# A change to a kernel

A Trainium2 kernel in Tile. Each change is traced through the code before it is run; then its result is given, and at the end why.

## The inputs

From the reference program:

~~~python
D_MODEL = 1024
BATCH = 1
SEQ = 1024
DEPTH = 2
DEC_BATCH = 8
DEC_SEQ = 1
PAST_LEN = 8192
PAGE_SIZE = 128
D_MIX = D_MODEL
D_POOL = D_MIX // 4
POOL_WINDOWS = (2, 4, 8, 16)
POOL_GROUPS = len(POOL_WINDOWS)
POOL_CG = D_POOL // POOL_GROUPS
POOL_BUF = max(POOL_WINDOWS) - 1
HEAD_DIM = 64
D_ATTN = D_MIX // 2
N_HEADS = D_ATTN // HEAD_DIM
N_KV = max(1, N_HEADS // 4)
Q_PER_KV = N_HEADS // N_KV
D_KV = N_KV * HEAD_DIM
WINDOW = 128
BLOCK = 128
ROPE_THETA = 10000.0
QK_EPS = 1e-6
D_RWKV = D_MIX - D_POOL - D_ATTN
RWKV_HEAD = 64
RWKV_HEADS = D_RWKV // RWKV_HEAD
LORA_W = 32
LORA_A = 32
D_SHIFT = 3 * D_RWKV + LORA_W + LORA_A
GN_EPS = 64e-5
NORM_EPS = 1e-6
D_IN = 2 * D_POOL + 2 * D_ATTN + 2 * D_KV + D_SHIFT + D_RWKV
kernel_name = "hymba_pool_swa_rwkv7_step"
_drawn_inputs = setup_inputs
def setup_inputs(seed: int = 0) -> dict:
    key = jax.random.key(seed)
    ks = jax.random.split(key, 32)
    f = jnp.float32
    nrm = lambda kk, shape, sc: jax.random.normal(kk, shape, f) * sc
    uni = lambda kk, shape, lo, hi: jax.random.uniform(kk, shape, f, lo, hi)
    return {
        'x_prompt': nrm(ks[0], (BATCH, SEQ, D_MODEL), 1.0),
        'x_sample': nrm(ks[1], (DEC_BATCH, DEC_SEQ, D_MODEL), 1.0),
        'state_pool': nrm(ks[2], (DEPTH, DEC_BATCH, POOL_BUF, D_POOL), 1.0),
        'cache_swa_k': nrm(ks[3], (DEPTH, DEC_BATCH, WINDOW, N_KV, HEAD_DIM), 1.0),
        'cache_swa_v': nrm(ks[4], (DEPTH, DEC_BATCH, WINDOW, N_KV, HEAD_DIM), 1.0),
        'state_rwkv_shift': nrm(ks[5], (DEPTH, DEC_BATCH, D_SHIFT), 1.0),
        'state_rwkv_wkv': nrm(ks[6], (DEPTH, DEC_BATCH, RWKV_HEADS, RWKV_HEAD, RWKV_HEAD), 0.3),
        'norm_g': 1.0 + nrm(ks[7], (DEPTH, D_MODEL), 0.05),
        'w_in': nrm(ks[8], (DEPTH, D_MODEL, D_IN), D_MODEL ** -0.5),
        'w_out': nrm(ks[9], (DEPTH, D_MIX, D_MODEL), D_MIX ** -0.5),
        'pool_w': nrm(ks[10], (DEPTH, POOL_GROUPS, POOL_CG, POOL_CG), POOL_CG ** -0.5),
        'pool_scale': 1.0 + nrm(ks[11], (DEPTH, D_POOL), 0.1),
        'q_norm_g': 1.0 + nrm(ks[12], (DEPTH, HEAD_DIM), 0.05),
        'k_norm_g': 1.0 + nrm(ks[13], (DEPTH, HEAD_DIM), 0.05),
        'attn_sinks': nrm(ks[14], (DEPTH, N_HEADS), 0.5),
        'rwkv_mu': uni(ks[15], (DEPTH, D_SHIFT), 0.0, 1.0),
        'rwkv_w0': uni(ks[16], (DEPTH, D_RWKV), -5.0, 1.0),
        'rwkv_w_up': nrm(ks[17], (DEPTH, LORA_W, D_RWKV), 0.5 * LORA_W ** -0.5),
        'rwkv_a0': nrm(ks[18], (DEPTH, D_RWKV), 0.5),
        'rwkv_a_up': nrm(ks[19], (DEPTH, LORA_A, D_RWKV), 0.5 * LORA_A ** -0.5),
        'rwkv_k_k': 0.85 + nrm(ks[20], (DEPTH, D_RWKV), 0.05),
        'rwkv_k_a': 1.0 + nrm(ks[21], (DEPTH, D_RWKV), 0.05),
        'rwkv_r_k': nrm(ks[22], (DEPTH, D_RWKV), 0.1),
        'rwkv_ln_g': 1.0 + nrm(ks[23], (DEPTH, D_RWKV), 0.05),
        'rwkv_ln_b': nrm(ks[24], (DEPTH, D_RWKV), 0.02),
    }
def setup_inputs(seed=0):
    import zlib
    import numpy as np
    out = dict(_drawn_inputs(seed))
    spreads = {}
    factors = {'q_norm_g': 8.0, 'attn_sinks': 21.748, 'rwkv_ln_g': 2.802, 'rwkv_ln_b': 7.002}
    for name, (base, spread) in spreads.items():
        noise = np.random.default_rng([zlib.crc32(name.encode()), seed]).standard_normal(out[name].shape)
        drawn = base * np.exp(spread * noise) if base else spread * noise
        out[name] = __import__('jax').numpy.asarray(drawn.astype(out[name].dtype))
    for name, factor in factors.items():
        out[name] = (out[name] * factor).astype(out[name].dtype)
    return out
~~~

## The kernel

This version passes the check below. Parts that the changes do not touch are left out, as marked.

~~~python
# ... lines 1 to 5 stand in the diff
from concourse._compat import with_exitstack
F32 = mybir.dt.float32
F32R = mybir.dt.float32r
I32 = mybir.dt.int32
AF = mybir.ActivationFunctionType
ALU = mybir.AluOpType
AX = mybir.AxisListType
# ... lines 13 to 16 left out
HALF = 512
SPANS = [(0, 520), (520, 512)]
# ... lines 19 to 38 stand in the diff
C_ONE64 = 128
C_SEL = 256
C_GM = 384
C_MC = 512
C_MP = 640
C_SCAN = 768
# ... lines 45 to 51 stand in the diff
V_A0 = 17
V_KK = 19
# ... lines 54 to 68 left out
    + [("pg", 0), ("pg", 1), ("u", 0), ("u", 1)]
)
# ... lines 71 to 83 stand in the diff
            act_func_set_id=6,
            ins=[],
# ... lines 86 to 88 left out
    cst = sb.tile([128, C_END], F32, name="cst")
    vec = sb.tile([128, 2, V_END], F32, name="vec")
    D.dma_start(vec, I["vec"])
    ident = cst[:, C_ID:C_ID + 128]
# ... lines 93 to 96 left out
    small = sb.tile([128, 4], F32, name="small")
# ... lines 98 to 103 left out
    AR = sb.tile([128, 2, 8, 2, 2, 32], F32, name="AR")
    G.memset(AR.rearrange("p a c y e t -> p (a c y e t)"), 0.0)
    CA = pch.tile([128, 512], F32, name="CA")
    CB = pch.tile([128, 512], F32, name="CB")
    y0 = tc.dram_tile([8, 128, NT], F32, name="y0")
    def t5(name):
        return sb.tile([128, 528], F32, tag="t5", name=name, bufs=5)
    def xk(name):
        return sb.tile([128, 520], F32, tag="xk", name=name, bufs=3)
    def t2(name):
        return sb.tile([128, 256], F32, tag="t2", name=name, bufs=6)
    def accp(name):
        return pacc.tile([128, 512], F32, tag="acc", name=name)
    def attp(name):
        return patt.tile([128, 512], F32, tag="att", name=name)
    def rwp(name):
        return prw.tile([128, 512], F32, tag="rw", name=name)
    def tt(eng, out, a, b, op):
        eng.tensor_tensor(out=out, in0=a, in1=b, op=op)
    def act(out, in_, f, **kw):
        S.activation(out=out, in_=in_, func=f, **kw)
# ... lines 125 to 127 left out
    class Stream:
        def __init__(self):
            self.jobs = []
    class Job:
        def __init__(self, gen, at):
            self.gen, self.at, self.done = gen, at, False
    ch_s, rw_s, fin_s = Stream(), Stream(), Stream()
    at_s = (Stream(), Stream())
    streams = (ch_s, fin_s, rw_s) + at_s
    held = [False]
# ... lines 138 to 140 left out
        held[0] = True
    def drop():
        held[0] = False
    pe = [0.0, None]
    def placed(ins, cost):
        if pe[1] is not None:
            tc.add_manual_dep(
                ins.ins, pe[1].name,
                mybir.DependencyInfo(mybir.DependencyClass.NoSync, mybir.DependencyReason.DATA),
                reason="order of the streams",
# ... lines 151 to 156 stand in the diff
            n = max(64, 4 * n * lhsT.shape[0] // 128)
        placed(T.matmul(out=out, lhsT=lhsT, rhs=rhs, start=start, stop=stop, **kw), n)
    def transpose(out, in_, identity):
        placed(T.transpose(out=out, in_=in_, identity=identity), 2 * out.free_size())
    def spawn(stream, gen, delay=0.0):
        job = Job(gen, pe[0] + delay)
        stream.jobs.append(job)
# ... lines 164 to 174 stand in the diff
                step(st)
    def need(*jobs):
        for job in jobs:
            while not job.done:
                st = min((st for st in streams if st.jobs), key=lambda st: st.jobs[0].at)
                if DEBUG and st.jobs[0].at > pe[0]:
                    print("wait", round(pe[0], 1), round(st.jobs[0].at - pe[0], 2), job.gen.__name__, st.jobs[0].gen.__name__)
                pe[0] = max(pe[0], st.jobs[0].at)
                step(st)
    def wload_half(src, h):
        st = sb.tile([128, 4, 128], F32, tag="wst", name="wst", bufs=2)
        D.dma_start(st, src[:, 4 * h:4 * h + 4, :])
        hi = sb.tile([128, 4, 128], F32R, tag="wh", name="wh", bufs=3)
        S.copy(out=hi, in_=st)
        lo = sb.tile([128, 4, 128], F32R, tag="wl", name="wl", bufs=3)
        tt(G, lo, st, hi, ALU.subtract)
        return hi, lo
    warm_w = []
    def wload(src):
        if warm_w:
            w = list(warm_w)
            warm_w.clear()
            return w
# ... lines 198 to 203 stand in the diff
            for i, (a, b) in enumerate(((wh, xh), (wh, xl), (wl, xh))):
                mm(
# ... lines 206 to 212 stand in the diff
            sb.tile([128, 520], F32R, tag="hh", name="hh", bufs=10),
            sb.tile([128, 520], F32R, tag="hl", name="hl", bufs=10),
        )
    def make_h(l, H, ss):
        c0, n = SPANS[H]
        src = I["x"] if l == 0 else y0
        fresh = ss is None
        start = fresh and H == 0
        if fresh:
            ss = sb.tile([128, 520], F32, tag="ss", name="ss", bufs=2)
            s2 = ss if not start else t5("s2")
        out = []
        for k in range(8):
            g = vec[:, l, V_G + k:V_G + k + 1]
            x = (t5 if start and k in (2, 4, 5, 7) else xk)("xh")[:, :n]
            D.dma_start(x, src[k, :, c0:c0 + n])
# ... lines 229 to 235 stand in the diff
            if not fresh:
                continue
# ... lines 238 to 250 left out
        ps = psum("pn")
        mm(out=ps[:, :m], lhsT=all1, rhs=ss[:, o:o + m], start=True, stop=True)
# ... lines 253 to 255 left out
    def vc(l, i, rows=slice(0, 128)):
# ... lines 257 to 260 left out
        L = Layer()
        L.l = l
        vd = sb.tile([128, 10], F32, tag="vd", name="vd", bufs=2)
        V.tensor_scalar(out=vd[:, 0:4], in0=vec[:, l, V_W0:V_W0 + 4], scalar1=-1.0, scalar2=None, op0=ALU.mult)
# ... lines 265 to 267 left out
        V.tensor_scalar(out=vd[:, 6:8], in0=vec[:, l, V_KK:V_KK + 2], scalar1=1024.0, scalar2=None, op0=ALU.mult)
        V.tensor_scalar(out=vd[:, 8:9], in0=vec[:, l, V_QG:V_QG + 1], scalar1=0.125, scalar2=None, op0=ALU.mult)
        L.vd = vd
        L.zr = tc.dram_tile([3, 2, 128, SEQ], F32, name=f"zr{l}")
        L.zw = tc.dram_tile([64, SEQ], F32, name=f"zw{l}")
        L.zs = sb.tile([128, 7, 9], F32, tag="zs", name="zs")
        L.S = None
# ... lines 275 to 277 left out
    def rin_tile(L, H, xs, t):
# ... lines 279 to 282 left out
        ev = t5("ev")
        accs = [project(w, xs, o, m) for o, m in CHUNKS[H]]
# ... lines 285 to 291 stand in the diff
            D.dma_start(L.zw[:, cols], ev[:64, :HALF])
        else:
            D.dma_start(L.zr[i // 2, p, :, cols], ev[:, :HALF])
        if H == 0:
            G.tensor_copy(out=L.zs[:, i, 1:9], in_=ev[:, HALF:HALF + 8])
        else:
            G.tensor_copy(out=L.zs[:, i, 0:1], in_=ev[:, HALF - 1:HALF])
    def tanh_rows(xw, n):
        r = xw[0:32, :n]
        act(r, r, AF.Exp, scale=-2.0)
        V.tensor_scalar(out=r, in0=r, scalar1=BIG, scalar2=None, op0=ALU.min)
# ... lines 303 to 309 stand in the diff
        sq = tmp("sq")
        act(sq, xk_, AF.Square, scale=vc(l, V_KK + p))
        pk = psum[1]("kn")
# ... lines 313 to 319 stand in the diff
                out=ps[:, i * n:(i + 1) * n], lhsT=L.lw[:, i, p * 128:(p + 1) * 128], rhs=xw[:, :n],
                start=True, stop=True,
            )
        if small:
            sa = sb.tile([128, 2, 8], F32, tag="sas", name="sa")
        else:
            sa = sb.tile([128, 2, 256], F32, tag="sa", name="sa")
        act(sa[:, 0, :], ps[:, 0:n], AF.Exp, scale=-1.0, bias=vd[:, p:p + 1])
        act(sa[:, 1, :], ps[:, n:2 * n], AF.Exp, scale=-1.0, bias=vd[:, 2 + p:3 + p])
        V.tensor_scalar(out=sa, in0=sa, scalar1=BIG, scalar2=None, op0=ALU.min)
        act(sa, sa, AF.Ln, bias=1.0)
        act(sa, sa, AF.Exp, scale=-1.0)
        sig, a = sa[:, 0, :], sa[:, 1, :]
        act(rn, rn, AF.Ln, scale=LN2_20)
        act(rn, rn, AF.Exp, scale=-0.5)
        k2 = tmp("k2")
        V.tensor_scalar(
            out=k2, in0=a, scalar1=vc(l, V_KA + p), scalar2=vd[:, 4 + p:5 + p], op0=ALU.mult, op1=ALU.add
        )
        tt(V, k2, k2, xk_, ALU.mult)
        rk = tmp("rk")
        V.scalar_tensor_tensor(out=rk, in0=xr, scalar=vc(l, V_RK + p), in1=k2, op0=ALU.mult, op1=ALU.mult)
# ... lines 342 to 352 stand in the diff
        l = L.l
        t0 = 256 * g
        if g == 0:
            L.chained = -1
            L.lw = sb.tile([64, 2, 256], F32, tag="lw", name="lw")
            D.dma_start(L.lw, I["lora"][l])
        wal = sb.tile([64, 257], F32, tag="wal", name="wal")
        if g == 0:
            G.memset(wal[:, 0:1], 0.0)
            D.dma_start(wal[:, 1:257], L.zw[:, 0:256])
        else:
            D.dma_start(wal, L.zw[:, t0 - 1:t0 + 256])
        xw = sb.tile([64, 256], F32, tag="xw", name="xw")
        tt(G, xw, wal[:, 0:256], wal[:, 1:257], ALU.subtract)
# ... lines 367 to 370 left out
        R = Layer()
        R.bv = sb.tile([128, 2, 256], F32, tag="bv", name="bv", bufs=2)
        R.pc = sb.tile([128, 2, 8], F32, tag="pc", name="pc", bufs=2)
        xs = []
        for p in range(2):
# ... lines 376 to 379 left out
            else:
                D.dma_start(zl, L.zr[:, p, :, t0 - 1:t0 + 256].rearrange("i q c -> q i c"))
            x = sb.tile([128, 3, 256], F32, tag="xrkv", name="xrkv", bufs=2)
            tt(G, x, zl[:, :, 0:256], zl[:, :, 1:257], ALU.subtract)
            for i in range(3):
                V.scalar_tensor_tensor(
                    out=x[:, i, :], in0=x[:, i, :], scalar=vc(l, V_MU + 2 * i + p), in1=zl[:, i, 1:257],
# ... lines 387 to 401 stand in the diff
            )
            tt(G, sig, cs, sig, ALU.subtract)
            act(sig, sig, AF.Exp, scale=-CD)
            pin = t2("pin")
# ... lines 406 to 434 stand in the diff
                for p in range(2):
                    mm(
                        out=ps[64 * p:64 * p + 64, c, :],
                        lhsT=BK[:, p, 4 * b + c].rearrange("p x s -> p (x s)"),
                        rhs=AR[:, p, 4 * b + c].rearrange("p y e t -> p (y e t)"),
                        start=True, stop=True,
                    )
            tt(
# ... lines 443 to 459 stand in the diff
        G.tensor_copy(
            out=X.rearrange("p i t -> p (i t)")[:, 0:252].rearrange("p (i t) -> p i t", t=36)[:, :, 0:4],
            in_=cst[:, C_TI:C_TI + 4].unsqueeze(1).to_broadcast([128, 7, 4]),
        )
        G.tensor_copy(out=X[:, 7, 28:32], in_=cst[:, C_TI:C_TI + 4])
        for s in range(30, -1, -2):
# ... lines 466 to 468 left out
            tt(
                V, pr[:, :ni, :, :nr], X[:, i0:, s:].unsqueeze(2).to_broadcast([128, ni, 2, nr]),
# ... lines 471 to 497 stand in the diff
        UV, GG, BT, TT, pc = R.UV, R.GG, R.BT, R.TT, R.pc
        osb = sb.tile([128, 8, 64], F32, tag="osb", name="osb")
        if g == 0:
            s0 = sb.tile([128, 2, 64], F32, tag="S", name="S", bufs=2)
            G.memset(s0, 0.0)
            L.S = s0
        CE = (CA, CB)
# ... lines 505 to 519 left out
        for c in range(8):
            s0 = L.S
            Y = CA[:, 0:64]
            for p in range(2):
                rows = slice(64 * p + 32, 64 * p + 64)
                for e in range(2):
                    h = 2 * p + e
                    mm(
                        out=Y[32 * h:32 * h + 32], lhsT=GG[rows, c, 0, e, :], rhs=UV[rows, c, e, :],
                        start=True, stop=False, skip_group_check=True,
                    )
            for p in range(2):
                mm(
                    out=Y[64 * p:64 * p + 64], lhsT=AR[:, p, c, 0].rearrange("p e t -> p (e t)"), rhs=s0[:, p, :],
# ... lines 534 to 544 stand in the diff
                    mm(
                        out=CE[e][64 * p:64 * p + 32, 64:128],
# ... lines 547 to 558 stand in the diff
                    mm(
# ... lines 560 to 572 stand in the diff
        V.tensor_reduce(out=sm[:, 0:8], in_=osb, axis=AX.X, op=ALU.add)
        V.tensor_scalar(out=sm[:, 0:8], in0=sm[:, 0:8], scalar1=1.0 / 64, scalar2=None, op0=ALU.mult)
        tt(V, osb, osb, sm[:, 0:8].unsqueeze(2).to_broadcast([128, 8, 64]), ALU.subtract)
        sq = sb.tile([128, 8, 64], F32, tag="pr", name="gsq")
        act(sq, osb, AF.Square)
# ... lines 578 to 584 stand in the diff
                mm(
                    out=ps[64 * e:64 * e + 64, c].rearrange("p a t -> p (a t)"), lhsT=osb[:, c, :],
                    rhs=cst[:, C_SEL + 64 * e:C_SEL + 64 * e + 64], start=True, stop=True,
                )
        for p in range(2):
            o = ro[:, p, o0:o0 + 256]
# ... lines 591 to 597 left out
    def rwkv_sample(L, ro):
        l = L.l
        sh = sb.tile([128, 7, 8], F32, tag="sh", name="sh")
        D.dma_start(sh, I["shift"][l])
        cur = L.zs[:, :, 1:9]
        tt(V, sh, sh, cur, ALU.subtract)
        tt(V, sh, sh, vec[:, l, V_MU:V_MU + 7].unsqueeze(2).to_broadcast([128, 7, 8]), ALU.mult)
        tt(V, sh, sh, cur, ALU.add)
        xw = sh[0:64, 6, :]
        tanh_rows(xw, 8)
        tm = sb.tile([128, 8, 2, 8], F32, tag="tm", name="tm")
# ... lines 609 to 619 stand in the diff
            G.tensor_copy(out=tm[:, 4, p, :], in_=k2)
        yield from hold()
        eb = eye.unsqueeze(1).to_broadcast([128, 8, 64])
        o = sb.tile([128, 2, 8], F32, tag="so", name="so")
        for p in range(2):
            ss = sb.tile([128, 8, 64], F32, tag="pcur", name="ss")
            D.dma_start(ss, I["wkv"][l, :, p])
# ... lines 627 to 651 left out
        of = o.rearrange("p a b -> p (a b)")
        t = sb.tile([128, 2, 16], F32, tag="sg", name="sg")
        yield 2.0
        ps = attp("smean")
        mm(out=ps[:, :16], lhsT=one64, rhs=of, start=True, stop=True)
        V.scalar_tensor_tensor(out=of, in0=ps[:, :16], scalar=-1.0 / 64, in1=of, op0=ALU.mult, op1=ALU.add)
        act(t[:, 0, :], of, AF.Square)
        yield 1.5
        ps = attp("svar")
        mm(out=ps[:, :16], lhsT=one64, rhs=t[:, 0, :], start=True, stop=True)
        rsqrt_to(t[:, 1, :], ps[:, :16], 1.0 / 64, eps_g)
        tt(V, of, of, t[:, 1, :], ALU.mult)
        for p in range(2):
# ... lines 665 to 668 left out
            tt(V, o[:, p, :], o[:, p, :], tm[:, 0, p, :], ALU.add)
            d = ro[:, p, HALF:HALF + 8]
            tt(V, d, d, o[:, p, :], ALU.mult)
    def qk_tile(L, H, xs, t, dst, g):
        w = win(L.l, t)
        c0, n = SPANS[H]
        z = t5("z")[:, :n]
# ... lines 676 to 686 stand in the diff
                rsqrt_to(sq[:, o:o + m], ps[:, :m], 1.0 / 64, eps_n)
            V.scalar_tensor_tensor(out=z, in0=z, scalar=g, in1=sq, op0=ALU.mult, op1=ALU.mult)
            for b in range(4):
                D.dma_start(sq[32 * b:32 * b + 32], z[32 * (b ^ 1):32 * (b ^ 1) + 32])
            rope = sb.tile([128, 2, 520], F32, tag="rope", name="rope")
            D.dma_start(rope[:, :, :n], I["rope"][:, :, c0:c0 + n])
            tt(G, z, z, rope[:, 0, :n], ALU.mult)
            tt(V, sq, sq, rope[:, 1, :n], ALU.mult)
            dst(z, sq)
        return finish
    def k_dst(L, H):
        def put(z, sw):
# ... lines 699 to 701 left out
            if H == 0:
                L.knew = sb.tile([128, 8], F32, tag="knew", name="knew")
                tt(V, L.knew, z[:, HALF:], sw[:, HALF:], ALU.add)
            else:
                D.dma_start(O["k_p"][L.l], L.kT[:, SEQ - 128:SEQ])
        return put
    def v_tile(L, H, xs):
        w = win(L.l, ("av", 0))
# ... lines 710 to 719 stand in the diff
            for b in range(4):
                transpose(out=ps[:, b, :], in_=z[:, 128 * b:128 * b + 128], identity=ident)
            V.tensor_copy(out=L.vt[:, 4 * H:4 * H + 4, :], in_=ps)
            if H == 0:
                ps = accp("vts")
                transpose(out=ps[:8, :128], in_=z[:, HALF:HALF + 8], identity=ident)
                L.vsm = sb.tile([8, 128], F32, tag="vsm", name="vsm")
                V.tensor_copy(out=L.vsm, in_=ps[:8, :128])
            else:
                D.dma_start(O["v_p"][L.l], L.vt[:, 7, :])
# ... lines 730 to 733 left out
        V.tensor_reduce(out=mx, in_=s, axis=AX.X, op=ALU.max)
        tt(V, mx, mx, sink, ALU.max)
        tt(V, es, sink, mx, ALU.subtract)
        V.tensor_scalar(out=nm, in0=mx, scalar1=-1.0, scalar2=None, op0=ALU.mult)
# ... lines 738 to 741 left out
        V.reciprocal(out=su, in_=su)
        tt(V, s, s, su.unsqueeze(2).to_broadcast([rows, nh, 128]), ALU.mult)
    def attn_block(L, q, att, i, jp):
# ... lines 745 to 747 left out
        for e in range(2):
            if e:
                yield 0.5
            rows = slice(64 * e, 64 * e + 64)
            ps = attp("ps").rearrange("p (j b k) -> p j b k", j=2, b=2)
            lo = 1 if i == 0 else 0
# ... lines 754 to 760 left out
            V.copy_predicated(
                out=sm[:, e], mask=mask_p.bitcast(I32).unsqueeze(1).to_broadcast([128, 2, 128]), data=data
            )
        s4 = sm.rearrange("p e j k -> p (e j) k")
        sk = sb.tile([128, 4], F32, tag="sk", name="sk", bufs=2)
        G.tensor_copy(
            out=sk.rearrange("p (e j) -> p e j", e=2),
# ... lines 768 to 774 stand in the diff
            transpose(out=ps[:, h, :], in_=s4[:, h, :], identity=ident)
        pcur = sb.tile([128, 2, 256], F32, tag="pcur", name="pcur")
        tt(
            V, pcur.rearrange("p e (j q) -> p (e j) q", j=2), ps,
            mask_c.unsqueeze(1).to_broadcast([128, 4, 128]), ALU.mult,
        )
        if i:
            pprv = sb.tile([128, 2, 256], F32, tag="pprv", name="pprv")
            tt(
# ... lines 784 to 790 stand in the diff
            mm(out=po[rows, :256], lhsT=L.vt[:, i, rows], rhs=pcur[:, e, :], start=True, stop=(i == 0))
            if i:
                mm(out=po[rows, :256], lhsT=L.vt[:, i - 1, rows], rhs=pprv[:, e, :], start=False, stop=True)
# ... lines 794 to 798 left out
    def attn_sample(L, q, att):
        l = L.l
        yield from hold()
        kc = sb.tile([128, 8, 128], F32, tag="rope", name="kc")
        D.dma_start(kc[:, :, 0:127], I["kc"][l])
        V.tensor_copy(out=kc[:, :, 127:128], in_=L.knew.unsqueeze(2))
        D.dma_start(O["k_s"][l], kc)
        qp = sb.tile([128, 512], F32, tag="pcur", name="qp")
        G.memset(qp, 0.0)
        for e in range(2):
            rows = slice(64 * e, 64 * e + 64)
# ... lines 810 to 813 left out
        ps = attp("ps")
# ... lines 815 to 819 left out
        S.copy(out=s[:64, :128], in_=ps[:64, :128])
        softmax(s[:64, :128].unsqueeze(1), vec[:64, l, V_SKS:V_SKS + 1], 64, 1)
        yield 4.0
        ps = attp("pt")
        transpose(out=ps[:, :64], in_=s[:64, :128], identity=ident[:64, :64])
        pt = sb.tile([128, 64], F32, tag="pprv", name="pt")
        V.tensor_copy(out=pt, in_=ps[:, :64])
        vcs = sb.tile([128, 8, 128], F32, tag="rope", name="vcs")
# ... lines 828 to 831 left out
        ps = attp("po")
# ... lines 833 to 836 left out
        for e in range(2):
            rows = slice(64 * e, 64 * e + 64)
            for j in range(4):
                d = att[j][rows, HALF:HALF + 8]
                tt(V, d, ps[rows, 2 * j + e:2 * j + e + 57:8], d, ALU.mult)
        drop()
    def pool_tile(L, H, xs, i, po):
# ... lines 844 to 846 left out
        m0 = HALF
# ... lines 848 to 854 stand in the diff
                    tt(
                        V, L.pst[:, i, :, 15:16], acc[:, mv:m].unsqueeze(2),
                        xs[1][:, o + mv:o + m].unsqueeze(2), ALU.mult,
                    )
        LE = 16 + m0
        if H == 0:
            if i == 0:
                L.uh = sb.tile([128, 2, 16], F32, tag="uh", name="uh")
                L.pw = sb.tile([128, 2, 128], F32, tag="pw", name="pw")
                D.dma_start(L.pw, I["pool_w"][l])
            G.memset(u[:, 0:16], 0.0)
            G.tensor_copy(out=L.uh[:, i, :], in_=u[:, LE - 16:LE])
# ... lines 867 to 903 stand in the diff
                d = po[i][:, o:o + m]
                V.scalar_tensor_tensor(
                    out=d, in0=ps[:, :m], scalar=vc(l, V_PS + i), in1=d, op0=ALU.mult, op1=ALU.mult
                )
        return finish
    def gate_tile(L, H, xs, t, d):
        w = win(L.l, t)
        n = SPANS[H][1]
# ... lines 912 to 918 stand in the diff
        act(e, e, AF.Ln, bias=1.0)
        act(e, e, AF.Exp, scale=-1.0)
        tt(G, d[:, :n], d[:, :n], e, ALU.mult)
    fins = []
    def finish_later(gen):
        fins.append(spawn(fin_s, gen()))
# ... lines 925 to 927 left out
    def in_half(L, H, xs, first=None):
        l = L.l
        n = SPANS[H][1]
        jobs = []
# ... lines 932 to 936 left out
        ro = sb.tile([128, 2, 520], F32, tag="ro", name="ro", bufs=2)
# ... lines 938 to 966 left out
        if H == 0:
            L.pst = sb.tile([128, 2, 8, 16], F32, tag="pst", name="pst")
# ... lines 969 to 976 left out
        return po + att + [ro[:, 0, :], ro[:, 1, :]], jobs
    attn_jobs = []
    def need_all(jobs):
        while jobs:
            need(jobs.pop(0))
    def split_mix(H, mix):
        n = SPANS[H][1]
# ... lines 984 to 990 stand in the diff
        return out, None
    def out_half(l, H, ms):
# ... lines 993 to 996 left out
        ss = None if last else sb.tile([128, 520], F32, tag="ss", name="ss", bufs=2)
        for m in range(8):
            settle()
            w = wload(I["w_out"][l, m])
            xr = xk("xr")
# ... lines 1002 to 1008 stand in the diff
                if m == 0:
                    act(ss[:, :n], xr[:, :n], AF.Square)
                else:
                    sq = t5("sq")[:, :n]
                    act(sq, xr[:, :n], AF.Square)
                    tt(G, ss[:, :n], ss[:, :n], sq, ALU.add)
# ... lines 1015 to 1018 left out
    for _ in range(3):
        mm(out=wp, lhsT=wz[:, 0:128], rhs=wz, start=True, stop=True)
    xs = make_h(0, 0, None)
    L0 = open_layer(0)
    m00, j00 = in_half(L0, 0, xs, lambda: D.dma_start(cst, I["cst"]))
    xs = make_h(0, 1, None)
# ... lines 1025 to 1027 left out
    xs = make_h(1, 0, ss)
# ... lines 1029 to 1032 left out
    xs = make_h(1, 1, ss)
# ... lines 1034 to 1038 left out
def _consts():
# ... lines 1040 to 1050 left out
    for e in range(2):
        for y in range(2):
            t = np.arange(32)
# ... lines 1054 to 1059 stand in the diff
    for i in range(2):
        for half in range(2):
            w = (2, 4, 8, 16)[2 * i + half]
            rows = slice(64 * half, 64 * half + 64)
            c[rows, C_REC + 15 * i:C_REC + 15 * i + 15] = (
                np.float32(1.0) / np.minimum(np.arange(15) + 1, w).astype(np.float32)
# ... lines 1066 to 1072 left out
    cs, sn = np.cos(ang.astype(np.float64)), np.sin(ang.astype(np.float64))
    rope = np.stack([np.concatenate([cs] * 4), np.concatenate([-sn, sn, -sn, sn])], 1).astype(np.float32)
    return c, rope
def _layout(x):
    import numpy as np
    f = np.float32
    cst, rope = _consts()
# ... lines 1080 to 1098 left out
    rows = np.concatenate([r(256), 256 + hp, 768 + r(256)])
# ... lines 1100 to 1116 left out
    sk = x["attn_sinks"].reshape(2, 2, 4).transpose(0, 2, 1).reshape(2, 8)
# ... lines 1118 to 1128 left out
    sh = np.zeros((2, 128, 7, 8), f)
# ... lines 1130 to 1143 left out
def _unlayout(o):
# ... lines 1145 to 1147 left out
    ps = o["pool_s"][..., 1:].transpose(0, 3, 4, 2, 1).reshape(2, 8, 15, 256)
# ... lines 1149 to 1152 left out
    sh = np.concatenate(
# ... lines 1154 to 1161 left out
    return tuple(np.ascontiguousarray(a) for a in out)
# ... lines 1163 to 1171 left out
    I = {
        k: nc.dram_tensor(f"in_{k}_dram", v.shape, _mybir.dt.from_np(v.dtype), kind="ExternalInput").ap()
        for k, v in laid.items()
    }
# ... lines 1176 to 1182 left out
~~~

## The check

Each version is built for the chip and then run in the instruction-level simulator with its race detector on. The run must end, and the outputs must be finite and agree with the reference within bounds. A version can fail by a data race, a semaphore race, a deadlock, NaN or inf, wrong values, a read of memory that it has not written, or a refusal by the build. The simulator fills memory that was never written with NaN and refuses most reads of bytes that still belong to an earlier tile. Tile gives a tile its slot at its first write; tiles of one tag take their slots in the order in which the code first writes them, while other ready work may be reordered; a deadlock over slots is found when the kernel is built.

## Change 1, to the kernel above

~~~diff
--- before.py
+++ after.py
@@ -1,5 +1,5 @@
 import math
-from contextlib import ExitStack
+from contextlib import ExitStack, contextmanager
 import concourse.bass as bass
 import concourse.tile as tile
 from concourse import mybir
@@ -19,20 +19,11 @@
 CHUNKS = [[(0, 256), (256, 264)], [(0, 512)]]
 CD = math.exp(-0.5)
 BIG = 1.0e19
-LAT = 1.0
-HOP = 1.0
-W_DRAM = 6.0
-W_KN = 1.0
-W_MIX = 6.0
-W_TOK = 6.0
-W_GRAM = 3.0
-W_BT = 4.0
-W_TRI = 28.0
-W_GN = 8.0
-W_FIN = 1.0
-W_SM = 7.0
-W_PM = 1.5
-W_POOL = 5.0
+M0 = 0.3
+M1 = 1.0
+HOP = 0.0
+W_DRAM = 12.0
+W_LOAD = 3.0
 DEBUG = False
 LN2_20 = float(2.0 ** 20)
 C_ID = 0
@@ -45,7 +36,8 @@
 C_REC = 1024
 C_EYE = 1056
 C_TI = 1120
-C_END = 1124
+C_NM = 1124
+C_END = 1156
 V_G = 0
 V_MU = 8
 V_W0 = 15
@@ -71,13 +63,42 @@
 @with_exitstack
 def hybrid_step_kernel(ctx: ExitStack, tc: tile.TileContext, I, O):
     nc = tc.nc
-    V, S, G, T, D = nc.vector, nc.scalar, nc.gpsimd, nc.tensor, nc.sync
+    T, D = nc.tensor, nc.sync
+    clk = {}
+    seg = [0.0, False]
+    class Engine:
+        def __init__(self, eng, fixed, per):
+            self.eng, self.fixed, self.per = eng, fixed, per
+            clk[self] = 0.0
+        def __getattr__(self, name):
+            f = getattr(self.eng, name)
+            def call(*a, **kw):
+                out = kw["out"] if "out" in kw else a[0]
+                n = max([out.free_size()] + [kw[k].free_size() for k in ("in_", "in0") if k in kw])
+                cost = self.fixed + self.per * n
+                if seg[1]:
+                    clk[self] = max(clk[self], seg[0]) + cost
+                    seg[0] += cost + 0.2
+                else:
+                    seg[0] = clk[self] = max(clk[self], seg[0]) + cost
+                return f(*a, **kw)
+            return call
+    V = Engine(nc.vector, 0.07, 0.00104)
+    S = Engine(nc.scalar, 0.11, 0.00082)
+    G = Engine(nc.gpsimd, 0.16, 0.00208)
+    @contextmanager
+    def urgent():
+        was = seg[1]
+        seg[1] = True
+        with tc.high_priority():
+            yield
+        seg[1] = was
     sb = ctx.enter_context(tc.tile_pool(name="sb", bufs=1))
     pacc = ctx.enter_context(tc.tile_pool(name="pacc", bufs=3, space=PSUM))
     patt = ctx.enter_context(tc.tile_pool(name="patt", bufs=2, space=PSUM))
     prw = ctx.enter_context(tc.tile_pool(name="prw", bufs=1, space=PSUM))
     pch = ctx.enter_context(tc.tile_pool(name="pch", bufs=1, space=PSUM))
-    S.add_instruction(
+    nc.scalar.add_instruction(
         mybir.InstLoadActFuncSet(
             name=nc.get_next_instruction_name(),
             engine=mybir.EngineType.Activation,
@@ -151,6 +172,7 @@
             )
         pe[1] = ins.ins
         pe[0] += cost / 2400.0
+        seg[0] = max(seg[0], pe[0] + 0.1)
     def mm(out, lhsT, rhs, start=True, stop=True, **kw):
         n = out.free_size()
         if rhs.dtype == F32:
@@ -164,11 +186,15 @@
         return job
     def step(stream):
         job = stream.jobs[0]
+        was = seg[0]
+        at = seg[0] = pe[0]
         try:
-            job.at = pe[0] + LAT * next(job.gen)
+            job.at = next(job.gen)
+            job.at += max(at + M1 * (seg[0] - at) + M0, pe[0])
         except StopIteration:
             job.done = True
             stream.jobs.pop(0)
+        seg[0] = was
     def tick():
         for st in streams:
             while st.jobs and st.jobs[0].at <= pe[0]:
@@ -198,6 +224,7 @@
         return [wload_half(src, h) for h in range(2)]
     def project(w, xs, o, n):
         acc = accp("acc")
+        seg[0] = pe[0]
         for k in range(8):
             wh, wl = w[k // 4]
             xh, xl = xs[0][k]
@@ -206,7 +233,7 @@
                     out=acc[:, :n], lhsT=a[:, k % 4, :], rhs=b[:, o:o + n],
                     start=(k == 0 and i == 0), stop=(k == 7 and i == 2),
                 )
-            tick()
+                tick()
         return acc
     def split_pair():
         return (
@@ -229,7 +256,7 @@
             if start and k in (0, 2):
                 warm_w.append(wload_half(I["w_in"][l, 0], k // 2))
             hi, lo = split_pair()
-            with tc.high_priority():
+            with urgent():
                 act(hi[:, :n], x, AF.Copy, scale=g)
                 V.scalar_tensor_tensor(out=lo[:, :n], in0=x, scalar=g, in1=hi[:, :n], op0=ALU.mult, op1=ALU.subtract)
             out.append((hi, lo))
@@ -285,7 +312,7 @@
         for (o, m), acc in zip(CHUNKS[H], accs):
             if kind == "wa":
                 make_scale(xs[1], o, m, attp if L.l == 0 and H == 0 else accp)
-            with tc.high_priority():
+            with urgent():
                 scaled(xs, ev[:, o:o + m], acc, o, m)
         cols = slice(HALF * H, HALF * H + HALF)
         if kind == "wa":
@@ -303,7 +330,7 @@
         act(r, r, AF.Ln, bias=1.0)
         act(r, r, AF.Exp, scale=-1.0)
         V.tensor_scalar(out=r, in0=r, scalar1=2.0, scalar2=-1.0, op0=ALU.mult, op1=ALU.add)
-    def token_terms(L, psum, p, n, xr, xk_, xv, xw, bv, small, wait, out):
+    def token_terms(L, psum, p, n, xr, xk_, xw, small, out, before=None):
         l, vd = L.l, L.vd
         def tmp(name):
             return t2(name)[:, :n] if not small else sb.tile([128, 8], F32, tag="t2s", name=name, bufs=6)
@@ -313,7 +340,9 @@
         mm(out=pk[:, :n], lhsT=one64, rhs=sq, start=True, stop=True)
         rn = tmp("rn")
         V.tensor_scalar(out=rn, in0=pk[:, :n], scalar1=1.0e-24, scalar2=None, op0=ALU.max)
-        yield W_KN
+        yield 0.0
+        if before is not None:
+            before()
         ps = psum[0]("lora")
         for i in range(2):
             mm(
@@ -342,11 +371,10 @@
         kk = tmp("kk")
         V.scalar_tensor_tensor(out=kk, in0=xk_, scalar=vd[:, 6 + p:7 + p], in1=rn, op0=ALU.mult, op1=ALU.mult)
         tt(V, a, a, kk, ALU.mult)
-        yield wait
-        ps = psum[1]("bonus")
+        out.extend((sig, a, kk, k2, rk))
+    def bonus(ps, n, rk, xv, bv):
         mm(out=ps[:, :n], lhsT=one64, rhs=rk, start=True, stop=True)
         tt(V, bv, ps[:, :n], xv, ALU.mult)
-        out.extend((sig, a, kk, k2))
     def ch8(ap):
         return ap.rearrange("p (c t) -> p c t", t=32)
     def rwkv_prep(L, g, ro, jobs):
@@ -387,15 +415,8 @@
                     op0=ALU.mult, op1=ALU.add,
                 )
             xs.append(x)
-        yield W_MIX
-        for p in range(2):
-            x = xs[p]
-            terms = []
-            psum = (rwp, rwp) if p == 0 else (rwp, lambda name: CB)
-            yield from token_terms(
-                L, psum, p, 256, x[:, 0, :], x[:, 1, :], x[:, 2, :], xw, R.bv[:, p, :], False, W_TOK, terms
-            )
-            sig, kka, kk, k2 = terms
+        yield W_LOAD
+        def decays(p, sig):
             cs = t2("cs")
             V.tensor_tensor_scan(
                 out=cs, data0=cst[:, C_SCAN:C_SCAN + 256], data1=sig, initial=0.0, op0=ALU.mult, op1=ALU.add
@@ -406,29 +427,51 @@
             act(pin, cs, AF.Exp, scale=CD)
             act(cs, cs, AF.Exp, scale=-CD)
             S.copy(out=R.pc[:, p, :], in_=cs[:, 31:256:32])
-            if p == 0:
-                while g and L.chained < g - 1:
-                    yield 0.2
-                BK = sb.tile([128, 2, 8, 2, 32], F32, tag="f4", name="BK", bufs=3)
-                R.UV = UV = sb.tile([128, 8, 2, 64], F32, tag="f4", name="UV", bufs=3)
-                R.GG = GG = sb.tile([128, 8, 2, 2, 32], F32, tag="GG", name="GG")
-                R.BT = BT = sb.tile([128, 8, 128], F32, tag="BT", name="BT")
+            return cs, pin
+        def operands(p, sig, kka, kk, k2, cs, pin):
             tt(V, BK[:, p, :, 0, :], ch8(kka), ch8(pin), ALU.mult)
             tt(V, BK[:, p, :, 1, :], ch8(k2), ch8(pin), ALU.mult)
             for e in range(2):
                 rows = slice(64 * e, 64 * e + 64)
                 tt(V, AR[rows, p, :, 0, e, :], ch8(kk[rows]), ch8(sig[rows]), ALU.mult)
-                tt(V, AR[rows, p, :, 1, e, :], ch8(x[rows, 0, :]), ch8(cs[rows]), ALU.mult)
-            for b in range(2):
-                ps = (CA, CB)[b].rearrange("p (c v) -> p c v", c=4)
+                tt(V, AR[rows, p, :, 1, e, :], ch8(xs[p][rows, 0, :]), ch8(cs[rows]), ALU.mult)
+        def values(b):
+            ps = CA.rearrange("p (c v) -> p c v", c=4)
+            for p in range(2):
                 rows = slice(64 * p + 32, 64 * p + 64)
                 for c in range(4):
                     mm(
-                        out=ps[rows, c, :], lhsT=x[:, 2, (4 * b + c) * 32:(4 * b + c + 1) * 32], rhs=ident,
+                        out=ps[rows, c, :], lhsT=xs[p][:, 2, (4 * b + c) * 32:(4 * b + c + 1) * 32], rhs=ident,
                         start=True, stop=True,
                     )
+            for p in range(2):
+                rows = slice(64 * p + 32, 64 * p + 64)
                 S.copy(out=UV[rows, 4 * b:4 * b + 4].rearrange("p c e v -> p c (e v)"), in_=ps[rows])
-        yield W_GRAM
+        terms = []
+        yield from token_terms(L, (rwp, rwp), 0, 256, xs[0][:, 0, :], xs[0][:, 1, :], xw, False, terms)
+        sig, kka, kk, k2, rk = terms
+        cs, pin = decays(0, sig)
+        yield 0.0
+        while g and L.chained < g - 1:
+            yield 0.2
+        BK = sb.tile([128, 2, 8, 2, 32], F32, tag="f4", name="BK", bufs=3)
+        R.UV = UV = sb.tile([128, 8, 2, 64], F32, tag="f4", name="UV", bufs=3)
+        R.GG = GG = sb.tile([128, 8, 2, 2, 32], F32, tag="GG", name="GG")
+        R.BT = BT = sb.tile([128, 8, 128], F32, tag="BT", name="BT")
+        values(0)
+        def before():
+            operands(0, sig, kka, kk, k2, cs, pin)
+            bonus(CB, 256, rk, xs[0][:, 2, :], R.bv[:, 0, :])
+        terms = []
+        yield from token_terms(
+            L, (rwp, lambda name: CB), 1, 256, xs[1][:, 0, :], xs[1][:, 1, :], xw, False, terms, before
+        )
+        sig, kka, kk, k2, rk = terms
+        cs, pin = decays(1, sig)
+        operands(1, sig, kka, kk, k2, cs, pin)
+        yield 0.0
+        values(1)
+        yield 0.0
         for b in range(2):
             ps = (rwp("gram") if b == 0 else CA).rearrange("p (c v) -> p c v", c=4)
             for c in range(4):
@@ -443,17 +486,47 @@
                 V, GG[:, 4 * b:4 * b + 4].rearrange("p c y e t -> p c (y e t)"), ps,
                 cst[:, C_GM:C_GM + 128].unsqueeze(1).to_broadcast([128, 4, 128]), ALU.mult,
             )
-        nd = tc.dram_tile([4, 8, 32, 32], F32, name=f"nd{l}_{g}")
-        for p in range(2):
-            for e in range(2):
-                D.dma_start(nd[2 * p + e].rearrange("c s t -> s c t"), GG[64 * p:64 * p + 32, :, 0, e, :])
+        for c in range(8):
+            for p in range(2):
+                for e in range(2):
+                    rows, h = slice(64 * e, 64 * e + 64), 2 * p + e
+                    mm(
+                        out=CB[32 * h:32 * h + 32, 32 * c:32 * c + 32], lhsT=BK[rows, p, c, 0, :],
+                        rhs=AR[rows, p, c, 0, e, :], start=True, stop=True,
+                    )
+        bonus(rwp("bonus"), 256, rk, xs[1][:, 2, :], R.bv[:, 1, :])
+        ns = sb.tile([128, 8, 32], F32, tag="TT", name="ns")
+        tt(
+            V, ns, CB[:, 0:256].rearrange("p (c t) -> p c t", c=8),
+            cst[:, C_NM:C_NM + 32].unsqueeze(1).to_broadcast([128, 8, 32]), ALU.mult,
+        )
         N = sb.tile([128, 32, 32], F32, tag="f4", name="N", bufs=3)
         Nf = N.rearrange("p s t -> p (s t)")
-        D.dma_start(Nf, nd.rearrange("h c s t -> (h c) (s t)").unsqueeze(1).to_broadcast([32, 4, 1024]))
+        V.transpose(
+            out=N.rearrange("p s t -> p t s"),
+            in_=ns.rearrange("p c t -> p t c").unsqueeze(3).to_broadcast([128, 32, 8, 4]),
+        )
+        for p in range(2):
+            tt(
+                G, BK[:, p].rearrange("p c x s -> p c (x s)"), BK[:, p].rearrange("p c x s -> p c (x s)"),
+                R.pc[:, p, :].unsqueeze(2).to_broadcast([128, 8, 64]), ALU.mult,
+            )
+        yield 0.0
+        for b in range(2):
+            ps = (rwp("bkt") if b == 0 else CB).rearrange("p (c v) -> p c v", c=4)
+            for c in range(4):
+                for p in range(2):
+                    mm(
+                        out=ps[64 * p:64 * p + 64, c, :],
+                        lhsT=BK[:, p, 4 * b + c].rearrange("p x s -> p (x s)"),
+                        rhs=ident, start=True, stop=True,
+                    )
+            S.copy(out=BT[:, 4 * b:4 * b + 4, :], in_=ps)
         pr = sb.tile([128, 8, 2, 32], F32, tag="pr", name="pr")
         prf = pr.rearrange("p i s u -> p (i s) u")
         tt(V, prf, N[:, 1::2, :], Nf[:, 1::66].unsqueeze(2).to_broadcast([128, 16, 32]), ALU.mult)
         tt(V, N[:, 0::2, :], N[:, 0::2, :], prf, ALU.add)
+        yield 0.0
         G.memset(Nf[:, 0:1024:33], 1.0)
         X = sb.tile([128, 8, 32], F32, tag="X", name="X")
         G.memset(X, 0.0)
@@ -471,27 +544,12 @@
                 N[:, s:s + 2, s:].unsqueeze(1).to_broadcast([128, ni, 2, nr]), ALU.mult,
             )
             V.tensor_reduce(out=X[:, i0:, s:s + 2], in_=pr[:, :ni, :, :nr], axis=AX.X, op=ALU.add)
+            yield 0.0
         R.TT = TT = sb.tile([128, 8, 8, 4], F32, tag="TT", name="TT")
         V.transpose(
             out=TT.rearrange("p c i q -> p i c q"), in_=X.rearrange("p i (c q) -> p i c q", q=4)
         )
-        jobs.append(spawn(ch_s, rwkv_chain(L, g, ro, R), W_TRI))
-        for p in range(2):
-            tt(
-                G, BK[:, p].rearrange("p c x s -> p c (x s)"), BK[:, p].rearrange("p c x s -> p c (x s)"),
-                R.pc[:, p, :].unsqueeze(2).to_broadcast([128, 8, 64]), ALU.mult,
-            )
-        yield W_BT
-        for b in range(2):
-            ps = (rwp("bkt") if b == 0 else CB).rearrange("p (c v) -> p c v", c=4)
-            for c in range(4):
-                for p in range(2):
-                    mm(
-                        out=ps[64 * p:64 * p + 64, c, :],
-                        lhsT=BK[:, p, 4 * b + c].rearrange("p x s -> p (x s)"),
-                        rhs=ident, start=True, stop=True,
-                    )
-            S.copy(out=BT[:, 4 * b:4 * b + 4, :], in_=ps)
+        jobs.append(spawn(ch_s, rwkv_chain(L, g, ro, R), seg[0] - pe[0] + M0))
     def rwkv_chain(L, g, ro, R):
         l = L.l
         o0 = 256 * (g % 2)
@@ -534,11 +592,11 @@
                     start=False, stop=True, skip_group_check=True,
                 )
             ys = sb.tile([128, 64], F32, tag="ys", name="ys", bufs=2)
-            with tc.high_priority():
+            with urgent():
                 V.tensor_copy(out=ys, in_=Y)
             if c:
                 outputs(c - 1, last)
-            yield HOP
+            yield 0.0
             for e in range(2):
                 for p in range(2):
                     h = 2 * p + e
@@ -547,12 +605,12 @@
                         lhsT=TT[32 * h:32 * h + 32, c].rearrange("p i q -> p (i q)"),
                         rhs=ys[32 * h:32 * h + 32, :], start=True, stop=True,
                     )
-            with tc.high_priority():
+            with urgent():
                 for p in range(2):
                     rows = slice(64 * p, 64 * p + 32)
                     S.copy(out=UV[rows, c, 0, :], in_=CA[rows, 64:128])
                     V.tensor_copy(out=UV[rows, c, 1, :], in_=CB[rows, 64:128])
-            yield HOP
+            yield 0.0
             s1 = sb.tile([128, 2, 64], F32, tag="S", name="S", bufs=2)
             for p in range(2):
                 for e in range(2):
@@ -560,13 +618,13 @@
                         out=CE[p][64 * e:64 * e + 64, 128:192], lhsT=BT[64 * p:64 * p + 64, c, 64 * e:64 * e + 64],
                         rhs=UV[64 * p:64 * p + 64, c, e, :], start=True, stop=True,
                     )
-                with tc.high_priority():
+                with urgent():
                     V.scalar_tensor_tensor(
                         out=s1[:, p, :], in0=s0[:, p, :], scalar=pc[:, p, c:c + 1], in1=CE[p][:, 128:192],
                         op0=ALU.mult, op1=ALU.add,
                     )
             last, L.S = s0, s1
-            yield HOP
+            yield 0.0
         outputs(7, last)
         L.chained = g
         sm = sb.tile([128, 16], F32, tag="gsm", name="gsm")
@@ -578,7 +636,7 @@
         V.tensor_reduce(out=sm[:, 8:16], in_=sq, axis=AX.X, op=ALU.add)
         rsqrt_to(sm[:, 8:16], sm[:, 8:16], 1.0 / 64, eps_g)
         tt(V, osb, osb, sm[:, 8:16].unsqueeze(2).to_broadcast([128, 8, 64]), ALU.mult)
-        yield W_GN
+        yield 0.0
         ps = rwp("back").rearrange("p (c a t) -> p c a t", c=8, a=2)
         for c in range(8):
             for e in range(2):
@@ -609,11 +667,10 @@
         for p in range(2):
             yield 6.0
             terms = []
-            yield from token_terms(
-                L, (attp, attp), p, 8, sh[:, p, :], sh[:, 2 + p, :], sh[:, 4 + p, :], xw, tm[:, 0, p, :], True, 4.0,
-                terms,
-            )
-            sig, kka, kk, k2 = terms
+            yield from token_terms(L, (attp, attp), p, 8, sh[:, p, :], sh[:, 2 + p, :], xw, True, terms)
+            sig, kka, kk, k2, rk = terms
+            yield 5.0
+            bonus(attp("bonus"), 8, rk, sh[:, 4 + p, :], tm[:, 0, p, :])
             act(tm[:, 1, p, :], sig, AF.Exp, scale=-CD)
             G.tensor_copy(out=tm[:, 2, p, :], in_=kka)
             G.tensor_copy(out=tm[:, 3, p, :], in_=kk)
@@ -676,11 +733,11 @@
         sq = t5("sq")[:, :n]
         for o, m in CHUNKS[H]:
             acc = project(w, xs, o, m)
-            with tc.high_priority():
+            with urgent():
                 scaled(xs, z[:, o:o + m], acc, o, m)
             act(sq[:, o:o + m], z[:, o:o + m], AF.Square)
         def finish():
-            yield W_FIN
+            yield 0.0
             for o, m in CHUNKS[H]:
                 ps = accp("qn")
                 mm(out=ps[:, :m], lhsT=one64, rhs=sq[:, o:o + m], start=True, stop=True)
@@ -710,10 +767,10 @@
         z = t5("z")
         for o, m in CHUNKS[H]:
             acc = project(w, xs, o, m)
-            with tc.high_priority():
+            with urgent():
                 scaled(xs, z[:, o:o + m], acc, o, m)
         def finish():
-            yield W_FIN
+            yield 0.0
             if H == 0:
                 L.vt = sb.tile([128, 8, 128], F32, tag="vt", name="vt")
             ps = accp("vtr").rearrange("p (b v) -> p b v", b=4)
@@ -768,7 +825,7 @@
             in_=vec[:, l, V_SK:V_SK + 8].rearrange("p (e j) -> p e j", e=2)[:, :, 2 * jp:2 * jp + 2],
         )
         softmax(s4, sk, 128, 4)
-        yield W_SM
+        yield 0.0
         yield from hold()
         ps = attp("pt").rearrange("p (h q) -> p h q", h=4)
         for h in range(4):
@@ -784,7 +841,7 @@
                 V, pprv.rearrange("p e (j q) -> p (e j) q", j=2), ps,
                 pcur.rearrange("p e (j q) -> p (e j) q", j=2), ALU.subtract,
             )
-        yield W_PM
+        yield 0.0
         po = attp("po")
         for e in range(2):
             rows = slice(64 * e, 64 * e + 64)
@@ -848,7 +905,7 @@
         u = t5("u")
         for o, m in CHUNKS[H]:
             acc = project(w, xs, o, m)
-            with tc.high_priority():
+            with urgent():
                 mv = min(m, m0 - o)
                 scaled(xs, u[:, 16 + o:16 + o + mv], acc, o, mv)
                 if mv < m:
@@ -867,37 +924,41 @@
         else:
             G.tensor_copy(out=u[:, 0:16], in_=L.uh[:, i, :])
             D.dma_start(O["pool_p"][l, :, i, :], u[:, LE - 15:LE])
-        a = t5("pa")
-        b = t5("pb")
-        tt(V, a[:, 1:LE], u[:, 1:LE], u[:, 0:LE - 1], ALU.add)
-        lo, hi = slice(0, 64), slice(64, 128)
-        if i == 0:
-            tt(V, b[hi, 3:LE], a[hi, 3:LE], a[hi, 1:LE - 2], ALU.add)
-            fin = ((lo, a, 2), (hi, b, 4))
-        else:
-            tt(V, b[:, 3:LE], a[:, 3:LE], a[:, 1:LE - 2], ALU.add)
-            tt(V, a[:, 7:LE], b[:, 7:LE], b[:, 3:LE - 4], ALU.add)
-            tt(V, b[hi, 15:LE], a[hi, 15:LE], a[hi, 7:LE - 8], ALU.add)
-            fin = ((lo, a, 8), (hi, b, 16))
-        pd = t5("pd")
-        for rows, s, wn in fin:
-            f = 0
-            if H == 0:
-                f = 15
-                tt(V, pd[rows, 0:15], s[rows, 16:31], cst[rows, C_REC + 15 * i:C_REC + 15 * i + 15], ALU.mult)
-                tt(V, pd[rows, 0:15], pd[rows, 0:15], u[rows, 16:31], ALU.subtract)
-            V.scalar_tensor_tensor(
-                out=pd[rows, f:m0], in0=s[rows, 16 + f:LE], scalar=1.0 / wn, in1=u[rows, 16 + f:LE],
-                op0=ALU.mult, op1=ALU.subtract,
-            )
-            if H == 0:
-                V.tensor_reduce(out=pd[rows, m0:n], in_=L.pst[rows, i, :, 16 - wn:16], axis=AX.X, op=ALU.add)
+        def finish():
+            a = t5("pa")
+            b = t5("pb")
+            tt(V, a[:, 1:LE], u[:, 1:LE], u[:, 0:LE - 1], ALU.add)
+            yield 0.0
+            lo, hi = slice(0, 64), slice(64, 128)
+            if i == 0:
+                tt(V, b[hi, 3:LE], a[hi, 3:LE], a[hi, 1:LE - 2], ALU.add)
+                fin = ((lo, a, 2), (hi, b, 4))
+            else:
+                tt(V, b[:, 3:LE], a[:, 3:LE], a[:, 1:LE - 2], ALU.add)
+                yield 0.0
+                tt(V, a[:, 7:LE], b[:, 7:LE], b[:, 3:LE - 4], ALU.add)
+                yield 0.0
+                tt(V, b[hi, 15:LE], a[hi, 15:LE], a[hi, 7:LE - 8], ALU.add)
+                fin = ((lo, a, 8), (hi, b, 16))
+            pd = t5("pd")
+            for rows, s, wn in fin:
+                yield 0.0
+                f = 0
+                if H == 0:
+                    f = 15
+                    tt(V, pd[rows, 0:15], s[rows, 16:31], cst[rows, C_REC + 15 * i:C_REC + 15 * i + 15], ALU.mult)
+                    tt(V, pd[rows, 0:15], pd[rows, 0:15], u[rows, 16:31], ALU.subtract)
                 V.scalar_tensor_tensor(
-                    out=pd[rows, m0:n], in0=pd[rows, m0:n], scalar=1.0 / wn, in1=L.pst[rows, i, :, 15],
+                    out=pd[rows, f:m0], in0=s[rows, 16 + f:LE], scalar=1.0 / wn, in1=u[rows, 16 + f:LE],
                     op0=ALU.mult, op1=ALU.subtract,
                 )
-        def finish():
-            yield W_POOL
+                if H == 0:
+                    V.tensor_reduce(out=pd[rows, m0:n], in_=L.pst[rows, i, :, 16 - wn:16], axis=AX.X, op=ALU.add)
+                    V.scalar_tensor_tensor(
+                        out=pd[rows, m0:n], in0=pd[rows, m0:n], scalar=1.0 / wn, in1=L.pst[rows, i, :, 15],
+                        op0=ALU.mult, op1=ALU.subtract,
+                    )
+            yield 0.0
             for o, m in CHUNKS[H]:
                 ps = accp("pool")
                 mm(out=ps[:, :m], lhsT=L.pw[:, i, :], rhs=pd[:, o:o + m], start=True, stop=True)
@@ -912,7 +973,7 @@
         e = t5("e")[:, :n]
         for o, m in CHUNKS[H]:
             acc = project(w, xs, o, m)
-            with tc.high_priority():
+            with urgent():
                 scaled(xs, d[:, o:o + m], acc, o, m)
         act(e, d[:, :n], AF.Exp, scale=-1.0)
         V.tensor_scalar(out=e, in0=e, scalar1=BIG, scalar2=None, op0=ALU.min)
@@ -984,7 +1045,7 @@
         out = []
         for k in range(8):
             hi, lo = split_pair()
-            with tc.high_priority():
+            with urgent():
                 S.copy(out=hi[:, :n], in_=mix[k][:, :n])
                 tt(V, lo[:, :n], mix[k][:, :n], hi[:, :n], ALU.subtract)
             out.append((hi, lo))
@@ -1002,7 +1063,7 @@
             D.dma_start(xr[:, :n], xsrc[m, :, c0:c0 + n])
             for o, k in CHUNKS[H]:
                 acc = project(w, ms, o, k)
-                with tc.high_priority():
+                with urgent():
                     tt(V, xr[:, o:o + k], acc[:, :k], xr[:, o:o + k], ALU.add)
             D.dma_start(ydst[m, :, c0:c0 + n], xr[:, :n])
             if not last:
@@ -1054,6 +1115,7 @@
             m = (s[:, None] < t[None, :]) if y == 0 else (s[:, None] <= t[None, :])
             sign = np.where((isk == 0) & (y == 0), -1.0, 1.0)[:, None]
             c[:, C_GM + 64 * y + 32 * e:C_GM + 64 * y + 32 * e + 32] = m * sign
+    c[:, C_NM:C_NM + 32] = -1.0 * (s[:, None] < np.arange(32)[None, :])
     c[:, C_MC:C_MC + 128] = (p[:, None] <= p[None, :])
     c[:, C_MP:C_MP + 128] = (p[None, :] > p[:, None])
     c[:, C_SCAN:C_SCAN + 256] = (np.arange(256) % 32 != 0)
~~~

### Trace

**Step 1. Hunks in order.**
- Constants: wait weights are replaced by `M0`, `M1`, `HOP = 0.0`, `W_DRAM`, `W_LOAD`. `C_NM = 1124`, `C_END = 1156`.
- `Engine` wrappers for V, S, G keep a model clock `seg`. `urgent()` wraps `tc.high_priority()`. `add_instruction` goes to `nc.scalar`.
- `placed`, `step` and `project`: job times come from `seg`; `tick()` now runs after every matmul.
- `token_terms`: the bonus moves to a helper, `before` is added, and `rk` is returned.
- `rwkv_prep`: split into `decays`, `operands`, `values`. CA now serves both `values` halves.
- The DRAM tile `nd` is replaced by 32 matmuls into CB, `ns` (tag "TT") and `V.transpose` into `N` (tag "f4"). `BT` is built before the triangular solve, and the chain is spawned last.
- Chain, qk, v, gate, mix: `urgent` and zero yields. `rwkv_sample`: the bonus is separated.
- `pool_tile`: window sums move into `finish` with yields (tag "t5").
- `_consts`: `C_NM` is filled.

**Step 2. Can the host scheduling loop for ever?** `job.at += max(at + M1 * (seg[0] - at) + M0, pe[0])`, where `seg[0]` starts at `pe[0]` and never falls. With `yield 0.0` the next time is therefore at least `at + 0.3`. If no matmul was placed, that exceeds `pe[0]`, so `tick` leaves the loop. If matmuls were placed, the generator has advanced. `need` raises `pe[0]` to the smallest `at`. A generator polling `L.chained` moves 0.5 later each time, so `ch_s` gets its turn. `step` restores `seg[0]`. These loops end.

**Step 3. Wrapper arguments.** `out = kw["out"] if "out" in kw else a[0]` suits `G.memset(x, v)` and every printed keyword call. Whole tiles are passed too and need `free_size()`. The tiles already take `rearrange` and `unsqueeze` like the slices on which `mm` calls `free_size()`. Calls in omitted lines cannot be tested. No `yield` or `tick` stands inside a printed `urgent()` block.

**Step 4. Does `before` see the wrong operands?** The closure reads `sig, kka, kk, k2, cs, pin, rk` by name, and those names are rebound for p=1. `before()` runs inside the second `token_terms`, and the rebinding comes only after that `yield from` returns. It therefore sees the p=0 values. Tag "sa" has one buffer: p=0's last reads are in `operands(0, ...)`, and the p=1 `sa` is first written after `before()`.

**Step 5. Tag "t2", six slots.** For p=0 the order is sq, rn, k2, rk, kk, cs, pin. Six are written, and pin takes sq's freed slot. After `decays(0)` the live ones are k2, rk, kk, cs, pin: five. For p=1, sq takes rn's slot, and its last reader is the `kn` matmul. The new rn is written from that matmul's result, so sq is free by then. Six are live at the yield. `before()` frees k2, kk, cs, pin, and rk after the bonus, before the p=1 k2 is written. With slots drawn from a free pool this fits. A foreign t2 request in that gap waits, but `operands` allocates no t2 and can run ahead of it.

**Step 6. CA and CB.** The loop `while g and L.chained < g - 1` stands before `values(0)`, and `L.chained = g` follows `outputs(7, last)`. For g=1 to 3 the chain is finished with CA, CB, AR, GG, BT, UV and TT. The p=1 `kn` product lands in CB earlier than the bonus and is read into rn before the yield; `bonus(CB, ...)` then overwrites and reads it in one step. `values(0)` and `values(1)` both use CA, each copied to UV before leaving. For g=0 of layer 1, what orders the previous layer's chain is in omitted lines. AR, GG and BT depended on the same thing before, but the timing has changed, so this remains a risk.

**Step 7. Tag "f4", three slots.** UV, BK, N are first written in that order. At the next group UV takes a freed slot: old BK is last read by the `bkt` matmuls, old UV by the finished chain, and old N by the solve. The "TT" tag has one buffer: `ns` is last read by the transpose, and R.TT is written after the solve that depends on N. The previous R.TT is finished by Step 6's loop.

**Step 8. New matmuls into CB.** For c=0, p=0, e=0: K=64 on partitions 0-63, output partitions 0-31, columns 0-31. For e=1: K on 64-127, output 32-63. Last, c=7, h=3: output 96-127, columns 224-255. All 128×256 read values are written, within 1 KiB of the bank. Different row tiles do share a bank. The Trainium skill's PSUM page quotes a warning against simultaneous access to one bank from different row tiles, and reports measured errors for one bank × quadrant. Here quadrant h always gets row tile e = h mod 2, so no quadrant sees two. The chain's `Y[32 * h:32 * h + 32]` likewise takes row tiles 32 and 96 into separate quadrants of CA; that shows what the check exercises, not silicon safety. Each matmul is a single group with `start=True`, so a cleared bit costs nothing.

**Step 9. Is N the same matrix?** Formerly partition 32h+4c+q held `nd[h,c,s,t]`, which is `GG[64p+s, c, 0, e, t]`. Now `ns[32h+s, c, t]` is the dot product of BK column s and AR column t over head e's 64 rows. AR is zero in the other head's block, so this equals the 128-row product. The mask is -1 where s<t, matching sign -1 for isk=0, y=0. The transpose input for block t is (c, q) at index 4c+q; the output partition is 32h+4c+q, column s, stored at `N[.., s, t]`. It matches.

**Step 10. Are the transpose operands legal?** The input is [128,32,8,4] with a zero step in q, and the output view is [128,32,32]: both 1024 elements, in 32×32 blocks, all SBUF. The existing TT transpose uses F32 with three free dims. Unequal dim structure and the broadcast are new; no printed line forbids them.

**Step 11. BK scaling and BT.** The G multiply by `R.pc` follows the gram and CB matmuls in code, so Tile orders the write after those reads. `bkt` follows. CB is rewritten for b=1 after `ns` has read it. The chain is spawned after BT and TT.

**Step 12. Pool work in `finish`.** Now u, pa, pb, pd can be live across yields: four of five t5 slots, and the next u makes five. A sixth held behind an accumulator could stall PE order. `fin_s` is serial, so the code writes one pool's scratch after the other's. `settle`'s limit is in omitted lines. Pool sums are unchanged, and `L.pst` and `u` precede the spawn.

**Step 13. Ticks and sample path.** Foreign matmuls may fall between two of one accumulation group, but that group has its own `acc` bank. Ticks already fell between k values. In `rwkv_sample`, `rk` is consumed by the bonus before the next p, within six "t2s" slots.

**Step 14. Constants and space.** `cst` grows 128 bytes per partition. The added columns are written by `c[:, C_NM:C_NM + 32]`; `s` also serves the GM mask as the index within 32.

**Step 15. Weighing.** No certain fault follows. The riskiest new access is the broadcast transpose into N, whose mapping Step 9 closes through the `unsqueeze(3).to_broadcast([128, 32, 8, 4])` line. Slot pressure on t5 and the layer boundary come next, as possible deadlocks. The forecast is a pass.

Verdict before the run: it passes the check (chance of passing: 77 in 100).

### Result

The version deadlocked.

~~~text
DeadlockException: Deadlock detected!
Tile xr_9393 (needed by I-9394, InstDMACopy from kernel.py::1063) is waiting for a slot of tag 'xk' of pool 'sb' (bufs=3); all of that tag's slots are held by xr_9216, xr_9269, xr_9328.
Tile wst_9322 (needed by I-9323, InstDMACopy from kernel.py::212) is waiting for a slot of tag 'wst' (without tag= or offset=, a tile's tag is its name) of pool 'sb' (bufs=2); all of that tag's slots are held by wst_9263, wst_9316.
Tile wh_9265 (needed by I-9266, InstTensorCopy from kernel.py::84) is waiting for a slot of tag 'wh' (without tag= or offset=, a tile's tag is its name) of pool 'sb' (bufs=3); all of that tag's slots are held by wh_9206, wh_9212, wh_9259.
Tile X_11366 (needed by I-11367, InstMemset from kernel.py::84) is waiting for a slot of tag 'X' (without tag= or offset=, a tile's tag is its name) of pool 'sb' (bufs=1); all of that tag's slots are held by X_9093.
Tile sk_11304 (needed by I-11305, InstTensorCopy from kernel.py::84) is waiting for a slot of tag 'sk' (without tag= or offset=, a tile's tag is its name) of pool 'sb' (bufs=2); all of that tag's slots are held by sk_10740, sk_11172.
Tile ss_9366 (needed by I-9367, InstDMACopy from kernel.py::683) is waiting for a slot of tag 'pcur' of pool 'sb' (bufs=1); all of that tag's slots are held by ss_9073.
Tile rope_10464 (needed by I-10465, InstDMACopy from kernel.py::749) is waiting for a slot of tag 'rope' (without tag= or offset=, a tile's tag is its name) of pool 'sb' (bufs=1); all of that tag's slots are held by rope_10197.
Tile GG_8759 (needed by I-8922, InstTensorTensor from kernel.py::84) is waiting for a slot of tag 'GG' (without tag= or offset=, a tile's tag is its name) of pool 'sb' (bufs=1); all of that tag's slots are held by GG_7984.
[cut]
~~~

## Trying a fix

Step 6 left this open. `GG_8759` (I-8922) needs the sole GG slot, held by `GG_7984` until its chain's last read, likely layer 0's group 3. `while g and ...` lets layer 1's group 0 pass; `W_TRI = 28.0`'s replacement likely retimed it. Shared `AR`, `CA`, `CB` need the same guard. The message is cut.

~~~diff
--- before.py
+++ after.py
@@ -157,4 +157,5 @@
     streams = (ch_s, fin_s, rw_s) + at_s
     held = [False]
+    ended = [0]
     def hold():
         while held[0]:
@@ -453,5 +454,5 @@
         cs, pin = decays(0, sig)
         yield 0.0
-        while g and L.chained < g - 1:
+        while ended[0] < 4 * l + g:
             yield 0.2
         BK = sb.tile([128, 2, 8, 2, 32], F32, tag="f4", name="BK", bufs=3)
@@ -628,4 +629,5 @@
         outputs(7, last)
         L.chained = g
+        ended[0] += 1
         sm = sb.tile([128, 16], F32, tag="gsm", name="gsm")
         V.tensor_reduce(out=sm[:, 0:8], in_=osb, axis=AX.X, op=ALU.add)
~~~

The four groups of 256 tokens per layer make `4 * l + g` the number of chains that must end before shared storage is rewritten. Inside a layer this equals the old guard; at the boundary it adds the missing wait. Layer 1 now holds five t2 tiles longer, within six slots. Poll times rise by 0.5, so the chain gets its turn. A t5 shortage in the pool finishers, or sharing of `pr` by left-out sample lines, could still surface. A pass is more likely than not. Chance of passing: 68 in 100.

The patched version passed the check.

The patch adds a wait only at the layer boundary, so the pass bears out that the missing order between layers was the fault. The cut message does not show the whole cycle, and this version was not run on a chip. Which group's tile held the slot, and that the wait weights retimed it, stay guesses that lean on left-out lines. The patch cures the fault and keeps the change. It gives up the overlap of layer 1's first prep, past its guard, with layer 0's last chain. The `L.chained` lines are left unread in the printed code.

## Why change 1 failed

The rule comes from the code and Tile's message: a slot is freed only after its tile's last access, here a read, and `placed` chains PE instructions in code order. If a new prep's PE work is placed ahead of an old chain's matmuls and waits for a slot whose tile they still read, each waits for the other. `L.chained` belongs to one layer, so nothing printed ordered the layer boundary.

On a chip. The build stops while the instructions are being ordered, so no program exists and nothing reaches a chip.

The trace in hindsight. Step 6 reached the place: "For g=0 of layer 1, what orders the previous layer's chain is in omitted lines". It then left the place as a risk, adding that GG and BT "depended on the same thing before". Printed lines showed that the guard itself orders nothing there: `while g` skips zero, and `L.chained = -1` starts anew in each layer.

In the passing kernel the same hole was likely covered by timing. Its waits were `W_MIX` and `W_TOK` at 6.0 and `W_GRAM` at 3.0, and the chain was spawned before BT was built. The change put `W_LOAD` at 3.0 in place of `W_MIX`, removed the other two delays, spread yields through the solve and spawned the chain last.

Step 7 is false at the layer boundary. "old UV by the finished chain" and "The previous R.TT is finished by Step 6's loop" hold only for g=1 to 3. Neither step walked PE order through the single `rw` and GG buffers: the gram tile waits for its reader, the write of the new GG, and `bonus(rwp("bonus"), ...)` waits for the gram tile, likely ahead of the old chain's matmuls.

Step 12's t5 pressure is also in the patched version, which passed.

To carry over. When a change removes scheduling delays from interleaved generators that share single-buffer tiles and one forced PE order, test each handoff guard at the first group of the next layer. A guard that skips index zero, or whose counter is per layer, orders nothing there.
